# A change to a kernel

A Trainium2 kernel in raw Bass. Each change is traced through the code before it is run; then its result is given, and at the end why.

## The inputs

From the reference program:

~~~python
D_MODEL = 1024
BATCH = 1
SEQ = 512
DEPTH = 2
NORM_EPS = 1e-6
N_BUCKETS = 32
MAX_DISTANCE = 128
N_ATTN_HEADS = 8
SSM_HEADS = 8
SSM_HEAD_DIM = 64
SSM_D_INNER = SSM_HEADS * SSM_HEAD_DIM
SSM_GROUPS = 2
SSM_STATE = 128
SSM_CONV = 4
SSM_CHUNK = 128
SSM_CONV_CH = SSM_D_INNER + 2 * SSM_GROUPS * SSM_STATE
DSA_HEADS = N_ATTN_HEADS
DSA_HEAD_DIM = 64
IDX_HEADS = 4
IDX_DIM = 64
DSA_TOPK = 256
DSA_Q_BLOCK = 128
EVEN_SPLITS = (SSM_D_INNER, SSM_CONV_CH, SSM_HEADS, DSA_HEADS * DSA_HEAD_DIM, DSA_HEAD_DIM, DSA_HEAD_DIM, IDX_HEADS * IDX_DIM, IDX_DIM, IDX_HEADS)
EVEN_COLS = sum(EVEN_SPLITS)
EVEN_MIX = SSM_D_INNER + DSA_HEADS * DSA_HEAD_DIM
NSA_HEADS = N_ATTN_HEADS
NSA_KV_GROUPS = 2
NSA_HEAD_DIM = 128
NSA_KV_DIM = NSA_KV_GROUPS * NSA_HEAD_DIM
CMP_BLOCK = 32
CMP_STRIDE = 16
SEL_BLOCK = 64
SEL_TOPN = 16
WINDOW = 512
NSA_Q_BLOCK = 32
ODD_SPLITS = (NSA_HEADS * NSA_HEAD_DIM,) + (NSA_KV_DIM,) * 6 + (3 * NSA_HEADS,)
ODD_COLS = sum(ODD_SPLITS)
~~~

The reference program's inputs, by name, type and shape:

~~~text
x: float32 [1, 512, 1024]
rel_bias: float32 [32, 8]
attn_norm: float32 [2, 1024]
ffn_norm: float32 [2, 1024]
even_w_in: float32 [1, 1024, 2508]
even_conv_w: float32 [1, 4, 1024]
even_conv_b: float32 [1, 1024]
even_dt_bias: float32 [1, 8]
even_a_log: float32 [1, 8]
even_d_skip: float32 [1, 8]
even_ssm_norm: float32 [1, 512]
even_q_norm: float32 [1, 64]
even_k_norm: float32 [1, 64]
even_w_out: float32 [1, 1024, 1024]
odd_w_in: float32 [1, 1024, 2584]
odd_q_norm: float32 [1, 128]
odd_kc_norm: float32 [1, 128]
odd_ks_norm: float32 [1, 128]
odd_kw_norm: float32 [1, 128]
odd_cmp_pos_k: float32 [1, 32, 128]
odd_cmp_pos_v: float32 [1, 32, 128]
odd_cmp_k_w1: float32 [1, 4096, 128]
odd_cmp_k_w2: float32 [1, 128, 128]
odd_cmp_v_w1: float32 [1, 4096, 128]
odd_cmp_v_w2: float32 [1, 128, 128]
odd_w_out: float32 [1, 1024, 1024]
moe_router_group: float32 [2, 1024, 4]
moe_router_expert: float32 [2, 4, 1024, 8]
moe_w_gate: float32 [2, 32, 1024, 512]
moe_w_up: float32 [2, 32, 1024, 512]
moe_w_down: float32 [2, 32, 512, 1024]
~~~

## The kernel

This version passes the check below. Parts that the changes do not touch are left out, as marked.

~~~python
from contextlib import ExitStack, contextmanager
import numpy as np
import concourse.bass as bass
from concourse import mybir
F32 = mybir.dt.float32
BF16 = mybir.dt.bfloat16
I32 = mybir.dt.int32
ALU = mybir.AluOpType
ACT = mybir.ActivationFunctionType
AX = mybir.AxisListType
P = 128
SEQ, DM = 512, 1024
NT = SEQ // P
KD = DM // P
EPS = 1e-6
NEG = -1e30
CLAMP = 1e20
TAKEN = -3e38
NB, HEADS = 32, 8
# ... lines 20 to 38 left out
OG, OD = 2, 128
# ... lines 40 to 47 left out
MG, EPG = 4, 8
NE = MG * EPG
# ... lines 50 to 55 stand in the diff
NR = MG + NE
FH = FF // 2
EW = 2 * KD * FF + (FF // P) * DM
RING = 3
TRIPS = NE // RING
MORE = SEQ // CAP - 1
O_RING = 0
O_X = RING * EW
O_HT = O_X + NT * DM
O_ROWS = O_HT + KD * SEQ
# ... lines 66 to 76 left out
def wait_apart(eng, *waits):
    waits = [(sem, value if isinstance(value, int) else eng.to_reg(value)) for sem, value in waits]
    if not isinstance(waits[0][1], int):
        eng.wait_ge(waits[0][0], 1)
    for sem, value in waits:
        eng.wait_ge(sem, value)
class Chain:
    def __init__(self, eng, sem):
        self.eng, self.sem, self.n, self.term = eng, sem, 0, None
# ... lines 86 to 92 left out
    def loose(self, ins):
        self.n += 1
        ins.then_inc(self.sem, 1)
    def enter(self, i, per_trip):
        self.term, self.start, self.per = i * per_trip, self.n, per_trip
    def leave(self, trips):
        assert self.n - self.start == self.per, (self.n - self.start, self.per)
        self.n, self.term = self.start + trips * self.per, None
# ... lines 101 to 114 left out
def past(name):
    return COUNTS_ON[name][1] if name in COUNTS_ON else 0
# ... lines 117 to 119 left out
    def sb(self, name, shape, dt=F32):
        return self.ctx.enter_context(self.nc.sbuf_tensor(name, shape, dt))
# ... lines 122 to 126 left out
def bcast_rows(ap, n, parts=P):
    return bass.AP(ap.tensor, ap.offset, [[0, parts], [1, n]])
def split(ap, *dims):
    names = "abcd"[:len(dims)]
    return ap.rearrange(f"p ({' '.join(names)}) -> p {' '.join(names)}", **dict(zip(names, dims)))
def build(nc, ins, out):
    ctx = ExitStack()
    with ctx:
        ctx.enter_context(nc.allow_non_contiguous_dma(reason="small parameters, channels onto partitions"))
        env = Env(nc, ctx)
        sb, S = env.sb, env.s
        dram = lambda name, shape: nc.dram_tensor(name, shape, F32, kind="Internal").ap()
        arena = sb("arena", [P, ARENA])
        bank = [ctx.enter_context(nc.psum_tensor(f"bank{n}", [P, 512], F32)) for n in range(8)]
        def at(off, *dims):
            n = int(np.prod(dims))
            return split(arena[:, off:off + n], *dims) if len(dims) > 1 else arena[:, off:off + n]
        bias_row_d = dram("bias_row_d", [HEADS, BIAS_W])
        y_d = [dram(f"y_d{n}", [2 * NA, 512]) for n in range(2)]
        ident = sb("ident", [P, P])
# ... lines 147 to 151 left out
        score_base = sb("score_base", [P, SEQ])
        minus1 = sb("minus1", [P, 3])
        nhalf = sb("nhalf", [P, 36])
# ... lines 155 to 167 stand in the diff
        NORM = {"n0": 0, "m0n": 1, "n2": 2, "m1n": 3}
        TURN = {"n0": 0, "eo": 1, "m0n": 2, "n2": 3, "oo": 4, "m1n": 5}
        def rows_ready(eng, tag, tiles):
            eng.wait_ge(S("norm_row"), NT * NORM[tag] + tiles)
        def norm_act(act, tag, x_ready):
            for i in range(NT):
                x_ready(act, i)
                nc.scalar.activation(rows[:, i, :], xt[:, i, :], ACT.Square,
                                     accum_out=ss[:, i:i + 1]).then_inc(S("norm_sq"), 1)
# ... lines 177 to 184 left out
        def norm_row(dve, tag, i):
            dve.wait_ge(S("norm_rstd"), NT * NORM[tag] + i + 1)
            dve.wait_ge(S("gain_in"), 16 * (NORM[tag] + 1))
            nc.vector.scalar_tensor_tensor(rows[:, i, :], xt[:, i, :], rstd[:, i:i + 1], gain[:], ALU.mult,
                                           ALU.mult).then_inc(S("norm_row"), 1)
# ... lines 190 to 192 left out
        def turn_pe(pe, tag, src, ready, then=None):
            for i in range(NT + 1):
                if i == NT:
                    if then:
                        then(i - 1)
                    break
                ready(pe, i)
                for half in range(2):
                    if i >= 2:
                        pe.wait_ge(S(f"turn_out{half}"), NT * TURN[tag] + i - 1)
                    for k in range(4):
                        mm = nc.tensor.transpose(bank[(2 * i + half) % 4][:, k * P:(k + 1) * P],
                                                 src(i, 4 * half + k), ident[:])
                    mm.then_inc(S("turned"), 1)
                if then and i >= 1:
                    then(i - 1)
        def turn_evac(eng, tag, dst, i, half):
            eng.wait_ge(S("turned"), 2 * NT * TURN[tag] + 2 * i + half + 1)
            d = dst[:, 4 * half:4 * half + 4, i * P:(i + 1) * P]
            b = split(bank[(2 * i + half) % 4][:, :], 4, P)
            ins_ = nc.vector.tensor_copy(d, b) if half else nc.scalar.activation(d, b, ACT.Copy)
            ins_.then_inc(S(f"turn_out{half}"), 1)
# ... lines 215 to 221 left out
        class Attention:
# ... lines 223 to 346 left out
            def pool(self, pool):
                with pool.Fori(0, self.trips) as it:
                    for s in range(STAGES):
                        for i in range(NT):
# ... lines 351 to 378 stand in the diff
        xtok = at(e0, NT, DI)
# ... lines 380 to 395 left out
        O_EW = e0
# ... lines 397 to 404 left out
        krn = at(O_EW + 3328, NT, P)
        junk = at(O_ROWS + NT * DI, NT, DI)
# ... lines 407 to 416 stand in the diff
        conv_w = sb("conv_w", [P, TAPS, CT])
# ... lines 418 to 442 left out
        def even_sp(sp):
# ... lines 444 to 467 left out
            sp.wait_ge(S("ep_mm"), J_Q)
# ... lines 469 to 474 stand in the diff
            sp.dma_start(T, src).then_inc(S(done), 16)
        def even_pe(pe):
# ... lines 477 to 609 left out
# ... lines 610 to 616 stand in the diff
                turn_evac(act, "n0", hT, i, 0)
            for half in range(2):
                act.wait_ge(S("bias_mm"), half + 1)
                nc.scalar.activation(brow[0:HEADS, half * 512:(half + 1) * 512], bank[4 + half][0:HEADS, :],
                                     ACT.Copy).then_inc(S("brow"), 1)
# ... lines 622 to 680 left out
            for i in range(NT):
# ... lines 682 to 691 left out
                for g in range(SG):
                    nc.scalar.activation(yjunk[:, g * 256:(g + 1) * 256], y_t[:, g * 256:(g + 1) * 256], ACT.Square,
                                         accum_out=ssg[:, g:g + 1]).then_inc(S("y_sq"), 1)
# ... lines 695 to 708 left out
# ... lines 709 to 714 stand in the diff
                nonlocal steps
                steps += 1
                ins_.then_inc(S("pool_const"), 1)
            g_ = nc.gpsimd
            c(g_.memset(ident[:], 0.0)); c(g_.memset(ones[:], 1.0)); c(g_.memset(onesb[:], 1.0)); c(g_.memset(tri[:], 1.0))
# ... lines 720 to 728 stand in the diff
            c(g_.affine_select(out=ident[:], in_=ident[:], compare_op=ALU.not_equal, fill=1.0, base=0,
                               pattern=[[-1, P]], channel_multiplier=1))
# ... lines 731 to 734 left out
            c(g_.affine_select(out=score_base[:, SEQ - P:], in_=score_base[:, SEQ - P:], compare_op=ALU.is_ge, fill=NEG,
                               base=0, pattern=[[-1, P]], channel_multiplier=1))
# ... lines 737 to 775 left out
        def even_dve(dve, link):
# ... lines 777 to 825 left out
            for i in range(NT):
# ... lines 827 to 876 left out
                for g in range(SG):
                    cs = slice(g * 256, (g + 1) * 256)
                    ins_ = v_.scalar_tensor_tensor(rows_m[:, 0, i, cs], y_t[:, cs], ssg[:, g:g + 1], ssm_gain[:, cs],
# ... lines 880 to 891 left out
# ... lines 892 to 898 stand in the diff
# ... lines 899 to 903 left out
        def flat(ap):
            return ap.rearrange("p a b -> p (a b)")
        def even_weigh(a, pool, it, s, m, i):
            return nc.gpsimd.tensor_tensor(a.coef[:, m % 4, :], a.sums[:, m % 4, :], minus1[:, 0:2], ALU.pow)
        def even_finish(a, dve, link, it, s, m, i):
# ... lines 909 to 917 left out
        even_att = Attention("ea", even_branches, loop_pairs, HEADS // 4,
                             [at(RING * EW - SEQ, SEQ), at(O_XBCS, SEQ)],
# ... lines 920 to 926 stand in the diff
# ... lines 927 to 936 left out
        O_OW = 2 * EW
# ... lines 938 to 944 left out
        o_wo = [hT, ow[0]]
        o_mixT = at(O_OW + KD * 512, KD, SEQ)
# ... lines 947 to 980 left out
        def odd_pe(pe):
# ... lines 982 to 1047 left out
            pe.wait_ge(S("oq_out"), past("oq_out") + 2 * NT)
# ... lines 1049 to 1055 stand in the diff
                turn_evac(act, "n2", hT, i, 0)
            def ev(n, dst, src):
                act.wait_ge(S("op_mm"), past("op_mm") + n + 1)
                nc.scalar.activation(dst, src, ACT.Copy).then_inc(S("op_ev"), 1)
# ... lines 1060 to 1090 left out
            for half in range(2):
                for i in range(NT):
                    n = NT * half + i
                    act.wait_ge(S("oq_turned"), past("oq_turned") + n + 1)
                    nc.scalar.activation(oqT[:, 4 * half:4 * half + 4, i * P:(i + 1) * P], split(bank[2 + n % 2][:, :], 4, P),
                                         ACT.Copy, scale=qk_gain[:, 0:1]).then_inc(S("oq_out"), 1)
# ... lines 1097 to 1099 left out
            act.wait_ge(S("oss"), past("oss") + 3 * NT)
# ... lines 1101 to 1106 stand in the diff
            pool.wait_ge(S("opar_in"), past("opar_in") + 16 * 8)
            g_.tensor_scalar(qk_gain[:, 0:1], qk_gain[:, 0:1], OD ** -0.5, None, ALU.mult).then_inc(S("qscale"), 1)
# ... lines 1109 to 1123 left out
        def odd_dve(dve, link):
# ... lines 1125 to 1170 left out
            v_.tensor_tensor(kc_rows, kc_rows, kc_ss[:].unsqueeze(2).broadcast_to((NC, OG, OD)), ALU.mult).then_inc(S("kc_n"), 1)
            query_squares(1)
            scale_queries(1)
            dve.wait_ge(S("T_in1"), past("T_in1") + 16)
# ... lines 1175 to 1181 stand in the diff
            per = HPG // STAGES
# ... lines 1183 to 1217 left out
        odd_att = Attention("oa", [[o_compressed(i), o_branch(i, 0), o_branch(i, 1)] for i in range(NT)],
                            loop_heads, HEADS // STAGES,
                            [at(O_CT + n * SEQ, SEQ) for n in range(STAGES)],
                            [at(O_KROWS + n * TW, TW) for n in range(STAGES)],
# ... lines 1222 to 1239 stand in the diff
        xeT = at(m0, 4, P); m0 += 512
        hidT = at(m0, 2, P); m0 += 256
# ... lines 1242 to 1252 stand in the diff
        oh_g = at(r0, NT, MG); r0 += NT * MG
        es = at(r0, NT, EPG); r0 += NT * EPG
        oh_e = at(r0, 2, NT, EPG); r0 += 2 * NT * EPG
# ... lines 1256 to 1262 stand in the diff
        xrow = at(r0, NE); r0 += NE
# ... lines 1264 to 1267 left out
        pos = at(r0, 2 * NT); r0 += 2 * NT
        base = at(r0, 2 * NT); r0 += 2 * NT
        xbase = at(r0, 2 * NT); r0 += 2 * NT
        over = at(r0, 2 * NT); r0 += 2 * NT
        onesr = at(r0, NE); r0 += NE
        is_slot = at(r0, 2 * NT, 2, CAP); r0 += 2 * NT * P
        named = at(r0, 2 * NT, NE); r0 += 2 * NT * NE
        row_f = at(r0, NE); r0 += NE
# ... lines 1276 to 1301 stand in the diff
                    for h in range(2):
# ... lines 1303 to 1336 left out
        def rows_of_slots(dve, link, out_, src, f, missing, ready):
            dve.wait_ge(*ready)
# ... lines 1339 to 1366 stand in the diff
            pick_rows().then_inc(S(f"{t}_picked"), 1)
        def rows_out(act, t, c):
            act.wait_ge(S(f"{t}_picked"), c + 2)
            act.wait_ge(S(f"{t}_xturn"), c + 1)
            copy_picked().then_inc(S(f"{t}_rows"), 1)
# ... lines 1372 to 1402 left out
            nc.vector.tensor_tensor(hid, act_g, bank[1][:, FH:2 * FH], ALU.mult).then_inc(S(f"{t}_hid"), 1)
# ... lines 1404 to 1420 stand in the diff
            eng.wait_ge(S(f"{t}_yfree"), NE * (L + 1) + RING)
        def further(eng, t, layer, body, first=None, last=None, none=None):
            eng.wait_ge(S("m_routed"), past("m_routed") + layer + 1)
# ... lines 1424 to 1443 left out
        def moe_sp(sp, L, mixed, prev_norm, att):
# ... lines 1445 to 1448 left out
            for g in range(MG):
                sp.dma_start(router_w[L][:, :, MG + g * EPG:MG + (g + 1) * EPG],
                             ins["moe_router_expert"][L, g].rearrange("(k p) e -> p k e", p=P)).then_inc(S(f"{t}_rw"), 16)
            att.done(sp)
# ... lines 1453 to 1467 stand in the diff
                next_weights(RING * (TRIPS - 1) + u, u)
            if L == 0:
                odd_early(sp)
            def body(j):
                sp.wait_ge(S(f"{x}_step"), j * X_STEPS + 1)
                e = sp.value_load(more_i[0:1, bass.ds(j + 1, 1)], min_val=0, max_val=NE - 1)
                weights(sp, x, L, e, 0)
# ... lines 1475 to 1478 left out
        def moe_pe(pe, L):
            t, x = "m", f"mx{L}"
            pe.sem_inc(S(f"{x}_step"), 1)
            if L == 0:
                pe.sem_inc(S(f"{t}_dn"), 1)
# ... lines 1484 to 1500 stand in the diff
                    mm = nc.tensor.matmul(bank[5][:, i * NE:(i + 1) * NE], (tri_strict if j == i else onesb)[:], oh_sum[:, j, :],
# ... lines 1502 to 1504 left out
            mm.then_inc(S(f"{t}_cnt"), 1)
            pe.wait_ge(S(f"{t}_hi"), NT * (L + 1))
            pe.wait_ge(S(f"{t}_mid"), NT * (L + 1))
# ... lines 1508 to 1521 stand in the diff
                    picked(pe, t, c + 2)
                hid_turn(pe, t, c)
                down(pe, t, c, cu, u)
            per_expert(pe, L, body)
            def more(j):
                x_step(pe, x, j, X_ONES)
# ... lines 1528 to 1536 left out
                gate_up_mms(0).then_inc(S(f"{x}_step"), 1)
                x_step(pe, x, j, X_HID)
                turn_hidden().then_inc(S(f"{x}_step"), 1)
                x_step(pe, x, j, X_HT)
# ... lines 1541 to 1573 stand in the diff
                    rows_out(act, t, c + 2)
                y_out(act, t, c, u)
            per_expert(act, L, body)
            def more(j):
                x_step(act, x, j, X_SLOTS)
                copy_picked().then_inc(S(f"{x}_step"), 1)
                x_step(act, x, j, X_TURN)
                copy_x().then_inc(S(f"{x}_step"), 1)
                x_step(act, x, j, X_GU)
                nc.scalar.activation(act_g, bank[1][:, 0:FH], ACT.Silu).then_inc(S(f"{x}_step"), 1)
                x_step(act, x, j, X_DN)
                nc.scalar.activation(yb[:, 0, :], bank[3][:, :], ACT.Copy).then_inc(S(f"{x}_step"), 1)
            further(act, t, L, more, last=lambda n: wait_apart(act, (S(f"{x}_step"), n * X_STEPS + 1)),
                    none=lambda: fence(act, t, L))
            for i in range(NT):
                act.dma_start(y_rows[:, :, i, :], y_d[L].rearrange("(t k h) c -> t k (h c)", k=2, h=2)[i * P:(i + 1) * P]).then_inc(S(f"{t}_yin{i}"), 16)
# ... lines 1590 to 1600 stand in the diff
                scatter_y(t, L, e % RING, e)
# ... lines 1602 to 1610 left out
        def moe_dve(dve, L, link):
            t, x = "m", f"mx{L}"
            v_ = nc.vector
# ... lines 1614 to 1624 stand in the diff
                return ap.unsqueeze(2).broadcast_to((P, NT, n))
# ... lines 1626 to 1640 left out
            v_.tensor_tensor(small[:, 8, :], small[:, 6, :], small[:, 5, :], ALU.subtract).then_inc(S(f"{t}_d"), 1)
            for k in range(2):
                ins_ = v_.tensor_tensor(oh[:, k].rearrange("p i (g e) -> p i g e", g=MG), oh_g.unsqueeze(3).broadcast_to((P, NT, MG, EPG)),
# ... lines 1644 to 1649 stand in the diff
            link(v_.tensor_scalar(small[:, 9, :], small[:, 8, :], 1.0, None, ALU.add))
# ... lines 1651 to 1686 stand in the diff
                          (S(f"{t}_slots"), L + 1)).then_inc(S(f"{t}_slot_rows"), 1)
# ... lines 1688 to 1691 left out
            link(v_.tensor_scalar(more_i[:], more_f, float(NE - 1), None, ALU.min))
# ... lines 1693 to 1710 stand in the diff
                more_link.leave(NX)
                x_step(dve, x, j, X_G)
                nc.vector.tensor_tensor(hid, act_g, bank[1][:, FH:2 * FH], ALU.mult).then_inc(S(f"{x}_step"), 1)
# ... lines 1714 to 1743 left out
# ... lines 1744 to 1752 stand in the diff
# ... lines 1753 to 1781 left out
~~~

## The check

Each version is built for the chip and then run in the instruction-level simulator with its race detector on. The run must end, and the outputs must be finite and agree with the reference within bounds. A version can fail by a data race, a semaphore race, a deadlock, NaN or inf, wrong values, a read of memory that it has not written, or a refusal by the build. The simulator fills memory that was never written with NaN and refuses most reads of bytes that still belong to an earlier tile. The race detector takes semaphore waits and drains, with what follows from them, as order. Queue order serves between TensorE's matmuls and transposes, except in the row-tile case below; on another engine it does not order a compute instruction's write after an earlier compute instruction's read, whatever the distance. It also counts as data races, when nothing orders them, two engines on one PSUM bank and 32-partition quadrant, reads included; two matmuls from different row tiles of one tiling mode into one bank and quadrant; and two Pool instructions in which different Q7 cores both read or both write the same 16 partitions, the cores being counted from each operand's start partition. A wait on an engine's compute instruction covers its earlier compute instructions. Most reads of SBUF or PSUM bytes last written under another tensor's name are refused, padding included.

## Change 1, to the kernel above

~~~diff
--- before.py
+++ after.py
@@ -50,6 +50,7 @@
 FF = 512
 NA = 2 * SEQ
 CAP = 64
+AWAY = 1000
 NX = (NA - 1) // (CAP + 1)
 NBLK = NE + NX
 ROWS = NBLK * CAP
@@ -155,13 +156,24 @@
         iota32 = sb("iota32", [P, NE])
         row_off = sb("row_off", [P, NE])
         more_at = sb("more_at", [P, MORE])
-        first_rows = sb("first_rows", [P, CAP])
+        slots = sb("slots", [P, CAP])
         y_row = sb("y_row", [P, 2, NT])
         half_row = sb("half_row", [P, 1])
         slot_row = sb("slot_row", [P, NE + 1], I32)
         gain = sb("gain", [P, DM])
         ss = sb("ss", [P, NT])
         rstd = sb("rstd", [P, NT])
+        def half_of(ap):
+            return ap.bitcast(BF16)
+        HB = DM // 2
+        spare = [at(O_HT + n * HB, HB) for n in range(8)]
+        parts = [[half_of(spare[n]) for n in range(4)],
+                 [half_of(spare[4 + n]) for n in range(4)],
+                 [half_of(score_base[:]), half_of(at(O_ROWS, HB)), half_of(gain[:, 0:HB]), half_of(gain[:, HB:DM])]]
+        mT = at(2 * EW + 2 * KD * FF, KD, SEQ)
+        O_ROUTE = 2 * EW + KD * FF
+        rT = at(O_ROUTE, SEQ)
+        router_w = [sb(f"router_w{n}", [P, KD, NR]) for n in range(2)]
         xt = at(O_X, NT, DM)
         hT = at(O_HT, KD, SEQ)
         rows = at(O_ROWS, NT, DM)
@@ -351,28 +363,117 @@
                             self.weights_of(pool, it, s, i)
             def done(self, eng):
                 eng.wait_ge(self.sem("o"), self.after[2] + O_FIRST)
-        def outproj_pe(pe, tag, mixT, wo):
+        def route_out(i, n):
+            b, c = (bank[5], 0) if i == NT - 1 else (bank[3], i * P)
+            return b[0:NR, c:c + n * P]
+        def mix_turn_bank(i, half):
+            return bank[(2 * i + half) % 3]
+        def outproj_pe(pe, tag, mixT, wo, L):
+            nt = f"m{L}n"
             turned(pe, tag)
-            for half in range(2):
-                pe.wait_ge(S(f"{tag}_w{half}"), past(f"{tag}_w{half}") + 16)
-                for i in range(NT):
-                    n = half * NT + i
-                    if n >= 4:
-                        pe.wait_ge(S(f"{tag}_add"), past(f"{tag}_add") + n - 3)
-                    for k in range(KD):
-                        mm = nc.tensor.matmul(bank[4 + n % 4][:, :], mixT[:, k, i * P:(i + 1) * P], wo[half][:, k, :],
-                                              start=(k == 0), stop=(k == KD - 1))
-                    mm.then_inc(S(f"{tag}_mm"), 1)
-        def outproj_dve(dve, tag, next_tag):
+            def project(half, i):
+                n = half * NT + i
+                if i == 0:
+                    pe.wait_ge(S(f"{tag}_w{half}"), past(f"{tag}_w{half}") + 16)
+                if n >= 4:
+                    pe.wait_ge(S(f"{tag}_add"), past(f"{tag}_add") + n - 3)
+                for k in range(KD):
+                    mm = nc.tensor.matmul(bank[4 + n % 4][:, :], mixT[:, k, i * P:(i + 1) * P], wo[half][:, k, :],
+                                          start=(k == 0), stop=(k == KD - 1))
+                mm.then_inc(S(f"{tag}_mm"), 1)
+            def turn(i):
+                rows_ready(pe, nt, i + 1)
+                for half in range(2):
+                    if 2 * i + half >= 3:
+                        pe.wait_ge(S(f"turn_out{1 - half}"), NT * TURN[nt] + (2 * i + half - 3) // 2 + 1)
+                    for k in range(4):
+                        mm = nc.tensor.transpose(mix_turn_bank(i, half)[:, k * P:(k + 1) * P],
+                                                 rows[:, i, (4 * half + k) * P:(4 * half + k + 1) * P], ident[:])
+                    mm.then_inc(S("turned"), 1)
+            def route(i):
+                if i == 0:
+                    pe.wait_ge(S("m_rw"), past("m_rw") + 16 * 5 * (L + 1))
+                for half in range(2):
+                    pe.wait_ge(S(f"turn_out{half}"), NT * TURN[nt] + i + 1)
+                for k in range(KD):
+                    mm = nc.tensor.matmul(route_out(i, 1), router_w[L][:, k, :], mT[:, k, i * P:(i + 1) * P],
+                                          start=(k == 0), stop=(k == KD - 1))
+                if i >= NT - 2:
+                    mm.then_inc(S("m_rmm"), 1)
+            for i in range(NT):
+                project(0, i)
+            project(1, 0)
+            project(1, 1)
+            turn(0)
+            project(1, 2)
+            turn(1)
+            route(0)
+            project(1, 3)
+            turn(2)
+            route(1)
+            route(2)
+            turn(3)
+            route(3)
+            pe.wait_ge(S("m_rT"), 2 * (L + 1))
+            for i in range(NT):
+                mm = nc.tensor.transpose(bank[4][:, i * NR:(i + 1) * NR], rT[0:NR, i * P:(i + 1) * P], ident[0:NR, 0:NR])
+            mm.then_inc(S("m_lgt"), 1)
+        def outproj_act(act, tag, L):
+            nt = f"m{L}n"
+            for i in range(NT):
+                act.wait_ge(S(f"{tag}_add"), past(f"{tag}_add") + NT + i + 1)
+                nc.scalar.activation(rows[:, i, :], xt[:, i, :], ACT.Square,
+                                     accum_out=ss[:, i:i + 1]).then_inc(S("norm_sq"), 1)
+                if i >= 1:
+                    mix_turn_out(act, nt, i - 1, 0)
+                rows_ready(act, nt, i + 1)
+                nc.scalar.activation(parts[0][i], rows[:, i, :], ACT.Copy).then_inc(S("m_hi"), 1)
+                if i >= 1:
+                    middle_part(act, L, i - 1)
+            mix_turn_out(act, nt, NT - 1, 0)
+            for n, cols in enumerate((slice(0, 3 * P), slice(3 * P, 4 * P))):
+                act.wait_ge(S("m_rmm"), past("m_rmm") + 2 * L + n + 1)
+                nc.scalar.activation(rT[0:NR, cols], route_out(3 * n, 3 - 2 * n), ACT.Copy).then_inc(S("m_rT"), 1)
+            middle_part(act, L, NT - 1)
+        def outproj_dve(dve, tag, L):
+            nt = f"m{L}n"
             for half in range(2):
                 for i in range(NT):
                     n = half * NT + i
                     dve.wait_ge(S(f"{tag}_mm"), past(f"{tag}_mm") + n + 1)
                     xs = xt[:, i, half * 512:(half + 1) * 512]
                     nc.vector.tensor_tensor(xs, xs, bank[4 + n % 4][:, :], ALU.add).then_inc(S(f"{tag}_add"), 1)
-                    if half == 1 and i >= 1:
-                        norm_row(dve, next_tag, i - 1)
-            norm_row(dve, next_tag, NT - 1)
+                    if half == 1:
+                        if i >= 1:
+                            mix_turn_out(dve, nt, i - 1, 1)
+                        norm_row(dve, nt, i)
+                        if i >= 1:
+                            rest_part(dve, L, i - 1)
+                        if i == NT - 2:
+                            low_part(dve, L, 0)
+                            low_part(dve, L, 1)
+            mix_turn_out(dve, nt, NT - 1, 1)
+            low_part(dve, L, 2)
+            rest_part(dve, L, NT - 1)
+        def mix_turn_out(eng, nt, i, half):
+            eng.wait_ge(S("turned"), 2 * NT * TURN[nt] + 2 * i + half + 1)
+            d = mT[:, 4 * half:4 * half + 4, i * P:(i + 1) * P]
+            b = split(mix_turn_bank(i, half)[:, :], 4, P)
+            ins_ = nc.vector.tensor_copy(d, b) if half else nc.scalar.activation(d, b, ACT.Copy)
+            ins_.then_inc(S(f"turn_out{half}"), 1)
+        def rest_part(dve, L, i):
+            dve.wait_ge(S("m_hi"), NT * L + i + 1)
+            nc.vector.tensor_tensor(rows[:, i, :], rows[:, i, :], parts[0][i], ALU.subtract).then_inc(S("m_rest"), 1)
+        def middle_part(act, L, i):
+            act.wait_ge(S("m_rest"), NT * L + i + 1)
+            nc.scalar.activation(parts[1][i], rows[:, i, :], ACT.Copy).then_inc(S("m_mid"), 1)
+        def low_part(dve, L, i):
+            dve.wait_ge(S("m_mid"), NT * L + i + 1)
+            if i == 1:
+                dve.wait_ge(S("m_lo"), NT * L + 1)
+            if i >= 2:
+                dve.wait_ge(S("norm_row"), NT * (NORM[f"m{L}n"] + 1))
+            nc.vector.tensor_tensor(parts[2][i], rows[:, i, :], parts[1][i], ALU.subtract).then_inc(S("m_lo"), 1)
         e0 = O_RING
         T = at(e0, HEADS, TW); e0 += HEADS * TW
         xbcT = at(e0, CT, SEQ + TAPS - 1)
@@ -407,10 +508,10 @@
         kjunk = at(O_EW + 3328, NT, HD)
         tap = [at(O_ROWS + NT * DI, TAPS - 1, SEQ), at(O_QROWS, TAPS - 1, SEQ)]
         yjunk = at(O_EW + 3584, DI)
-        e_wo = [hT, at(O_EW + KD * 512, KD, 512)]
+        e_wo = [hT, at(2 * EW + KD * 512, KD, 512)]
         relu = at(O_ROWS, 2, SEQ)
         rows_m = at(O_ROWS, 2, NT, DI)
-        mixT = at(O_EW, KD, SEQ)
+        mixT = at(2 * EW, KD, SEQ)
         table = at(O_QROWS, BIAS_W)
         brow = at(O_QROWS + BIAS_W, BIAS_W)
         relb = sb("relb", [NB + 1, HEADS])
@@ -469,6 +570,8 @@
             sp.dma_start(ssm_gain, bcast_rows(ins["even_ssm_norm"][0], DI)).then_inc(S("ssm_gain_in"), 16)
             sp.wait_ge(S("ep_mm"), J_END)
             sp.dma_start(e_wo[0], ins["even_w_out"][0, :, 0:512].rearrange("(k p) c -> p k c", p=P)).then_inc(S("eo_w0"), 16)
+            sp.wait_ge(S("ssm_row"), NT)
+            sp.wait_ge(S("qk_turned"), 1)
             sp.dma_start(e_wo[1], ins["even_w_out"][0, :, 512:1024].rearrange("(k p) c -> p k c", p=P)).then_inc(S("eo_w1"), 16)
         def load_bias(sp, done):
             src = bass.AP(bias_row_d.tensor, 0, [[1, P], [BIAS_W, HEADS], [1, TW]])
@@ -610,7 +713,7 @@
             even_att.done(pe)
             pe.wait_ge(S("ssm_row"), NT)
             turn_pe(pe, "eo", lambda i, k: rows_m[:, k // 4, i, (k % 4) * P:(k % 4 + 1) * P], lambda e, i: None)
-            outproj_pe(pe, "eo", mixT, e_wo)
+            outproj_pe(pe, "eo", mixT, e_wo, 0)
         def even_act(act):
             norm_act(act, "n0", lambda e, i: e.wait_ge(S("x_in"), 16 * NT))
             for i in range(NT):
@@ -709,6 +812,7 @@
             even_att.act(act)
             for i in range(NT):
                 turn_evac(act, "eo", mixT, i, 0)
+            outproj_act(act, "eo", 0)
         def even_pool(pool):
             steps = 0
             def c(ins_):
@@ -720,9 +824,9 @@
             c(g_.memset(tri_strict[:], 1.0)); c(g_.memset(score_base[:], 0.0)); c(g_.memset(nhalf[:], -0.5))
             c(g_.memset(minus1[:], -1.0))
             c(g_.iota(iota32[:], [[1, NE]], base=0, channel_multiplier=0, allow_small_or_imprecise_dtypes=True))
-            c(g_.iota(row_off[:], [[CAP, NE]], base=0, channel_multiplier=0, allow_small_or_imprecise_dtypes=True))
+            c(g_.iota(row_off[:], [[CAP, NE]], base=AWAY, channel_multiplier=0, allow_small_or_imprecise_dtypes=True))
             c(g_.iota(more_at[:], [[CAP, MORE]], base=CAP, channel_multiplier=0, allow_small_or_imprecise_dtypes=True))
-            c(g_.iota(first_rows[:], [[1, CAP]], base=0, channel_multiplier=0, allow_small_or_imprecise_dtypes=True))
+            c(g_.iota(slots[:], [[1, CAP]], base=-AWAY, channel_multiplier=0, allow_small_or_imprecise_dtypes=True))
             c(g_.iota(y_row[:], [[2, 2], [4 * P, NT]], base=1, channel_multiplier=4, allow_small_or_imprecise_dtypes=True))
             c(g_.iota(half_row[:], [[1, 1]], base=0, channel_multiplier=1, allow_small_or_imprecise_dtypes=True))
             pool.wait_ge(S("pool_const"), steps)
@@ -892,7 +996,7 @@
             even_att.dve(dve, link)
             for i in range(NT):
                 turn_evac(dve, "eo", mixT, i, 1)
-            outproj_dve(dve, "eo", "m0n")
+            outproj_dve(dve, "eo", 0)
         @contextmanager
         def loop_pairs(eng, link=None):
             with eng.Fori(0, HEADS // 4) as it:
@@ -920,7 +1024,7 @@
                              [at(O_SCORE + n * 2 * TW, 2, TW) for n in range(STAGES)],
                              lambda it, s: flat(eqT[:, bass.ds(2 * it + s, 1), :]),
                              lambda it, s: split(arena[:, 0:HEADS * TW], HEADS // 2, 2, TW)[:, bass.ds(2 * it + s, 1), :, :],
-                             O_EW, even_weigh, even_finish)
+                             2 * EW + 2 * KD * 512, even_weigh, even_finish)
         o0 = HEADS * TW
         oqT = at(o0, HEADS, SEQ); o0 += HEADS * SEQ
         O_KROWS = o0
@@ -1049,7 +1153,7 @@
             odd_att.pe(pe)
             odd_att.done(pe)
             turn_pe(pe, "oo", lambda i, k: rows[:, i, k * P:(k + 1) * P], lambda e, i: None)
-            outproj_pe(pe, "oo", o_mixT, o_wo)
+            outproj_pe(pe, "oo", o_mixT, o_wo, 1)
         def odd_act(act):
             norm_act(act, "n2", lambda e, i: e.wait_ge(S("m_x"), 2 * i + 2))
             for i in range(NT):
@@ -1101,6 +1205,7 @@
             odd_att.act(act)
             for i in range(NT):
                 turn_evac(act, "oo", o_mixT, i, 0)
+            outproj_act(act, "oo", 1)
         def odd_pool(pool):
             g_ = nc.gpsimd
             norm_pool(pool, "n2")
@@ -1175,7 +1280,7 @@
             odd_att.dve(dve, link)
             for i in range(NT):
                 turn_evac(dve, "oo", o_mixT, i, 1)
-            outproj_dve(dve, "oo", "m1n")
+            outproj_dve(dve, "oo", 1)
         @contextmanager
         def loop_heads(eng, link=None):
             links = 2 * M + STAGES
@@ -1222,18 +1327,10 @@
                             lambda it, s: flat(oqT[:, bass.ds(2 * it + s, 1), :]),
                             lambda it, s: flat(T[:, bass.ds(2 * it + s, 1), :]),
                             o_work, odd_weigh, odd_finish, before=even_att)
-        router_w = [sb(f"router_w{n}", [P, KD, NR]) for n in range(2)]
         weight = sb("weight", [P, 2, NT])
         more_i = sb("more_i", [P, 1 + NX], I32)
         dest_f = sb("dest_f", [P, 2 * NT])
         blk_rows = sb("blk_rows", [P, CAP])
-        def half_of(ap):
-            return ap.bitcast(BF16)
-        HB = DM // 2
-        spare = [at(O_HT + n * HB, HB) for n in range(8)]
-        parts = [[half_of(gain[:, 0:HB]), half_of(gain[:, HB:DM]), half_of(score_base[:]), half_of(spare[4])],
-                 [half_of(spare[n]) for n in range(4)],
-                 [half_of(spare[5]), half_of(spare[6]), half_of(spare[7]), half_of(at(O_ROWS, HB))]]
         m0 = O_ROWS + HB
         pick = split(half_of(at(m0, NT * CAP // 2)), NT, CAP); m0 += NT * CAP // 2
         xe = at(m0, 512); m0 += 512
@@ -1242,11 +1339,12 @@
         act_g = at(m0, FH); m0 += FH
         hid = at(m0, FH); m0 += FH
         yb = at(m0, RING, 512); m0 += RING * 512
+        place = at(m0, NT, NE); m0 += NT * NE
         assert m0 <= O_ROWS + NT * DM
         y_rows = at(O_HT, 2, NT, DM)
         wgu = [at(u * EW, 2, KD, FF) for u in range(RING)]
         wd = [at(u * EW + 2 * KD * FF, FF // P, DM) for u in range(RING)]
-        r0 = 2 * EW + 2 * KD * FF
+        r0 = O_ROUTE + SEQ
         lgt = at(r0, NT, NR); r0 += NT * NR
         cand = at(r0, NT, EPG); r0 += NT * EPG
         eqs = at(r0, NT, EPG); r0 += NT * EPG
@@ -1256,7 +1354,6 @@
         prod = at(r0, 2 * NT, NE); r0 += 2 * NT * NE
         oh = at(r0, 2, NT, NE); r0 += 2 * NT * NE
         oh_sum = split(arena[:, r0:r0 + NT * NE // 2].bitcast(BF16), NT, NE); r0 += NT * NE // 2
-        before = at(r0, NT, NE); r0 += NT * NE
         load = at(r0, NE); r0 += NE
         xn = at(r0, NE); r0 += NE
         xend = at(r0, NE); r0 += NE
@@ -1276,26 +1373,22 @@
         no_row = at(r0, NE); r0 += NE
         x_slot = at(EW, 2 * NT, 2, CAP)
         x_row_f, x_no_row = at(EW + 1024, 1), at(EW + 1025, 1)
-        assert r0 <= RING * EW
+        assert r0 <= O_ROUTE + KD * FF
+        def one_weight(sp, t, layer, e, u, n):
+            src = ins[("moe_w_gate", "moe_w_up")[n]][layer, bass.ds(e, 1)].rearrange("e (h p j) f -> p (e h) (j f)", h=2, j=4)
+            sp.dma_start(wgu[u][:, n].rearrange("p (h j) f -> p h (j f)", h=2), src).then_inc(S(f"{t}_wgu{u}"), 16)
         def gate_up_weights(sp, t, layer, e, u):
-            for n, name in enumerate(("moe_w_gate", "moe_w_up")):
-                src = ins[name][layer, bass.ds(e, 1)].rearrange("e (h p j) f -> p (e h) (j f)", h=2, j=4)
-                sp.dma_start(wgu[u][:, n].rearrange("p (h j) f -> p h (j f)", h=2), src).then_inc(S(f"{t}_wgu{u}"), 16)
+            for n in range(2):
+                one_weight(sp, t, layer, e, u, n)
         def down_weights(sp, t, layer, e, u):
             src = ins["moe_w_down"][layer, bass.ds(e, 1)].rearrange("e (h p j) d -> p (e h) (j d)", h=2, j=2)
             sp.dma_start(wd[u].rearrange("p (h j) d -> p h (j d)", h=2), src).then_inc(S(f"{t}_wd{u}"), 16)
         def weights(sp, t, layer, e, u):
             gate_up_weights(sp, t, layer, e, u)
             down_weights(sp, t, layer, e, u)
-        def pick_ones(link):
-            for i in range(NT):
-                first = nc.vector.tensor_scalar(pick[:, i, :], blk_rows[:], dest_f[:, i:i + 1], None, ALU.is_equal)
-                (link if i == NT - 1 else link.loose)(first)
-            for i in range(NT):
-                both = nc.vector.scalar_tensor_tensor(pick[:, i, :], blk_rows[:], dest_f[:, NT + i:NT + i + 1],
-                                                      pick[:, i, :], ALU.is_equal, ALU.add)
-                link.loose(both) if i < NT - 1 else link(both)
-            return nc.vector.tensor_scalar(blk_rows[:], blk_rows[:], float(CAP), None, ALU.add)
+        def pick_ones(e):
+            return nc.vector.tensor_tensor(pick, place[:, :, bass.ds(e, 1)].broadcast_to((P, NT, CAP)),
+                                           slots[:].unsqueeze(1).broadcast_to((P, NT, CAP)), ALU.is_equal)
         def pick_rows():
             for part in range(3):
                 for i in range(NT):
@@ -1339,28 +1432,13 @@
             link.loose(nc.vector.tensor_scalar(missing, src, 0.5, 4.0 * NA, ALU.is_lt, ALU.mult))
             link(nc.vector.tensor_scalar(f, src, half_row[:, 0:1], None, ALU.add))
             return nc.vector.tensor_tensor(out_, f, missing, ALU.add)
-        def high_part(act, t, L, i):
-            nc.scalar.activation(parts[0][i], rows[:, i, :], ACT.Copy).then_inc(S(f"{t}_hi"), 1)
-        def middle_part(act, t, L, i):
-            if i < NT - 1:
-                act.wait_ge(S(f"{t}_rest"), (NT - 1) * L + i + 1)
-            else:
-                act.wait_ge(S(f"{t}_rest_last"), L + 1)
-            nc.scalar.activation(parts[1][i], rows[:, i, :], ACT.Copy).then_inc(S(f"{t}_mid"), 1)
-        def rest(eng, op, t, L, i):
-            eng.wait_ge(S(f"{t}_hi"), NT * L + i + 1)
-            op(rows[:, i, :], rows[:, i, :], parts[0][i],
-               ALU.subtract).then_inc(S(f"{t}_rest" if i < NT - 1 else f"{t}_rest_last"), 1)
-        def low_part(eng, op, t, L, i):
-            eng.wait_ge(S(f"{t}_mid"), NT * L + i + 1)
-            op(parts[2][i], rows[:, i, :], parts[1][i], ALU.subtract).then_inc(S(f"{t}_lo"), 1)
         (X_ONES, X_PICKED, X_SLOTS, X_ROWS, X_TURN, X_XT, X_GU, X_G, X_HID, X_HTURN, X_HT, X_DN, X_COPIED, X_Y) = range(1, 15)
         X_STEPS = 14
         def x_step(eng, x, j, step):
             eng.wait_ge(S(f"{x}_step"), j * X_STEPS + 1 + step)
-        def ones_for(dve, t, c, link):
-            wait_apart(dve, (S(f"{t}_picked"), c + 1))
-            pick_ones(link).then_inc(S(f"{t}_ones"), 1)
+        def ones_for(dve, t, c, e):
+            dve.wait_ge(S(f"{t}_picked"), c + 1)
+            pick_ones(e).then_inc(S(f"{t}_ones"), 1)
         def picked(pe, t, c):
             pe.wait_ge(S(f"{t}_ones"), c + 1)
             pe.wait_ge(S(f"{t}_rows"), c + 1)
@@ -1404,17 +1482,18 @@
         def hid_out(dve, t, c):
             dve.wait_ge(S(f"{t}_hturn"), c + 2)
             nc.vector.tensor_copy(hidT, split(bank[2][:, 0:2 * P], 2, P)).then_inc(S(f"{t}_hT"), 1)
-        def per_expert(eng, L, body, link=None):
-            with eng.Fori(0, TRIPS) as it:
-                if link:
-                    link.enter(it, 2 * NT * RING)
+        def per_expert(eng, L, body, first=None):
+            def one(e, cu, u, after):
+                body(e, e + L * NE, cu + L * uses(u), u, after)
+            for u in range(RING):
+                one(u, 0, u, 2)
+                if u == 0 and first:
+                    first()
+            with eng.Fori(1, TRIPS) as it:
                 for u in range(RING):
-                    body(it * RING + u, it * RING + u + L * NE, it + L * uses(u), u, 2)
-                if link:
-                    link.leave(TRIPS)
+                    one(it * RING + u, it, u, 2)
             for u in range(NE - RING * TRIPS):
-                e = RING * TRIPS + u
-                body(e, e + L * NE, TRIPS + L * uses(u), u, NE - 1 - e)
+                one(RING * TRIPS + u, TRIPS, u, NE - 1 - RING * TRIPS - u)
         def uses(u):
             return TRIPS + (1 if u < NE - RING * TRIPS else 0)
         def fence(eng, t, L):
@@ -1453,15 +1532,20 @@
             for u in range(2):
                 weights(sp, t, L, u, u)
             sp.wait_ge(S(f"{mixed}_add"), past(f"{mixed}_add") + 2 * NT)
-            gate_up_weights(sp, t, L, 2, 2)
-            sp.wait_ge(S(f"{t}_routed"), past("m_routed") + L + 1)
+            one_weight(sp, t, L, 2, 2, 0)
+            sp.wait_ge(S("m_rmm"), past("m_rmm") + 2 * (L + 1))
             down_weights(sp, t, L, 2, 2)
             def next_weights(c, u):
                 sp.wait_ge(S(f"{t}_gu"), c + 1 + L * NE)
                 gate_up_weights(sp, t, L, c + RING, u)
+                if u == 0 and isinstance(c, int) and c == 0:
+                    sp.wait_ge(S(f"{t}_routed"), past("m_routed") + L + 1)
+                    one_weight(sp, t, L, 2, 2, 1)
                 sp.wait_ge(S(f"{t}_dn"), c + 2 + L * NE)
                 down_weights(sp, t, L, c + RING, u)
-            with sp.Fori(0, TRIPS - 1) as it:
+            for u in range(RING):
+                next_weights(u, u)
+            with sp.Fori(1, TRIPS - 1) as it:
                 for u in range(RING):
                     next_weights(it * RING + u, u)
             for u in range(NE - RING * TRIPS):
@@ -1484,17 +1568,6 @@
                 pe.sem_inc(S(f"{t}_hturn"), 1)
                 pe.sem_inc(S(f"{t}_xturn"), 1)
                 pe.sem_inc(S(f"{t}_picked"), 1)
-            def route(i):
-                if i == 0:
-                    pe.wait_ge(S(f"{t}_rw"), past("m_rw") + 16 * 5 * (L + 1))
-                for half in range(2):
-                    pe.wait_ge(S(f"turn_out{half}"), NT * TURN[f"m{L}n"] + i + 1)
-                for k in range(KD):
-                    mm = nc.tensor.matmul(bank[4][:, i * NR:(i + 1) * NR], hT[:, k, i * P:(i + 1) * P], router_w[L][:, k, :],
-                                          start=(k == 0), stop=(k == KD - 1))
-                if i == NT - 1:
-                    mm.then_inc(S(f"{t}_rmm"), 1)
-            turn_pe(pe, f"m{L}n", lambda i, k: rows[:, i, k * P:(k + 1) * P], lambda e, i: rows_ready(e, f"m{L}n", i + 1), route)
             pe.wait_ge(S(f"{t}_oh"), past("m_oh") + L + 1)
             for i in range(NT):
                 for j in range(i + 1):
@@ -1508,14 +1581,17 @@
             pe.wait_ge(S(f"{t}_lo"), NT * (L + 1))
             picked(pe, t, L * NE)
             x_turn(pe, t, L * NE)
-            picked(pe, t, L * NE + 1)
-            pe.wait_ge(S(f"{t}_named"), L + 1)
-            for n in range(2 * NT):
-                mm = nc.tensor.matmul(bank[5][:, 0:NE], flat(is_slot[:, n]), named[:, n, :],
-                                      start=(n == 0), stop=(n == 2 * NT - 1))
-            mm.then_inc(S(f"{t}_slots"), 1)
+            def slot_names():
+                pe.wait_ge(S(f"{t}_named"), L + 1)
+                for n in range(2 * NT):
+                    mm = nc.tensor.matmul(bank[5][:, 0:NE], flat(is_slot[:, n]), named[:, n, :],
+                                          start=(n == 0), stop=(n == 2 * NT - 1))
+                mm.then_inc(S(f"{t}_slots"), 1)
             def body(e, c, cu, u, after):
                 gate_up(pe, t, c, cu, u)
+                if isinstance(c, int) and c == L * NE:
+                    picked(pe, t, c + 1)
+                    slot_names()
                 if after >= 1:
                     x_turn(pe, t, c + 1)
                 if after >= 2:
@@ -1541,33 +1617,23 @@
                 pe.wait_ge(S(f"{x}_wd0"), 16 * (j + 1))
                 down_mms(0).then_inc(S(f"{x}_step"), 1)
             further(pe, t, L, more)
-        def moe_act(act, L, x_ready):
+        def moe_act(act, L):
             t, x = "m", f"mx{L}"
             if L == 0:
                 act.sem_inc(S(f"{t}_xT"), 1)
                 act.sem_inc(S(f"{t}_y"), 1)
                 act.sem_inc(S(f"{t}_rows"), 1)
                 act.sem_inc(S(f"{t}_yfree"), RING)
-            norm_act(act, f"m{L}n", x_ready)
-            for i in range(NT):
-                turn_evac(act, f"m{L}n", hT, i, 0)
-                if i == 0:
-                    rows_ready(act, f"m{L}n", NT)
-                if i < NT - 1:
-                    high_part(act, t, L, i)
-            act.wait_ge(S(f"{t}_rmm"), past("m_rmm") + L + 1)
-            high_part(act, t, L, NT - 1)
-            for i in range(NT):
-                middle_part(act, t, L, i)
             act.wait_ge(S(f"{t}_d"), 2 * L + 1)
             nc.scalar.activation(small[:, 0:4, :], small[:, 0:4, :], ACT.Exp).then_inc(S(f"{t}_exp"), 1)
             act.wait_ge(S(f"{t}_d"), 2 * L + 2)
             nc.scalar.activation(small[:, 8, :], small[:, 8, :], ACT.Exp).then_inc(S(f"{t}_exp"), 1)
             rows_out(act, t, L * NE)
             x_out(act, t, L * NE)
-            rows_out(act, t, L * NE + 1)
             def body(e, c, cu, u, after):
                 silu(act, t, c)
+                if isinstance(c, int) and c == L * NE:
+                    rows_out(act, t, c + 1)
                 if after >= 1:
                     x_out(act, t, c + 1)
                 if after >= 2:
@@ -1590,11 +1656,6 @@
         def moe_pool(pool, L):
             t, x = "m", f"mx{L}"
             norm_pool(pool, f"m{L}n")
-            rest(pool, nc.gpsimd.tensor_tensor, t, L, NT - 1)
-            for i in range(NT):
-                if i == NT - 1:
-                    pool.wait_ge(S(f"{t}_lo"), NT * L + 1)
-                low_part(pool, nc.gpsimd.tensor_tensor, t, L, i)
             pool.wait_ge(S(f"{t}_slot_rows"), L + 1)
             for e in range(NE):
                 pool.wait_ge(S(f"{t}_y"), L * NE + e + 2)
@@ -1614,11 +1675,7 @@
             if L == 0:
                 dve.sem_inc(S(f"{t}_hid"), 1)
                 dve.sem_inc(S(f"{t}_hT"), 1)
-            for i in range(NT):
-                turn_evac(dve, f"m{L}n", hT, i, 1)
-                if i >= 1:
-                    rest(dve, v_.tensor_tensor, t, L, i - 1)
-            dve.wait_ge(S(f"{t}_rmm"), past("m_rmm") + L + 1)
+            dve.wait_ge(S("m_lgt"), L + 1)
             link(v_.tensor_copy(lgt, split(bank[4][:, 0:NT * NR], NT, NR)))
             gl_, el_ = lgt[:, :, 0:MG], lgt[:, :, MG:].rearrange("p i (g e) -> p i g e", g=MG)
             def bc(ap, n):
@@ -1644,6 +1701,13 @@
                                         oh_e[:, k].unsqueeze(2).broadcast_to((P, NT, MG, EPG)), ALU.mult)
                 link(ins_)
             v_.tensor_tensor(oh_sum, oh[:, 0], oh[:, 1], ALU.add).then_inc(S(f"{t}_oh"), 1)
+            low_part(dve, L, NT - 1)
+            dve.wait_ge(S(f"{t}_oh"), past("m_oh") + L + 1)
+            dve.wait_ge(S("m_lo"), NT * (L + 1))
+            dve.wait_ge(S(f"{t}_cnt"), past("m_cnt") + L + 1)
+            link(v_.scalar_tensor_tensor(place, oh_sum, -float(AWAY), split(bank[5][:, 0:NT * NE], NT, NE), ALU.mult, ALU.add))
+            for e in range(2):
+                ones_for(dve, t, L * NE + e, e)
             dve.wait_ge(S(f"{t}_exp"), 2 * L + 1)
             link(v_.tensor_reduce(small[:, 7, :].unsqueeze(2), small[:, 0:4, :].rearrange("p g i -> p i g"), AX.X, ALU.add))
             dve.wait_ge(S(f"{t}_exp"), 2 * L + 2)
@@ -1651,36 +1715,31 @@
             link(v_.tensor_tensor(small[:, 9, :], small[:, 9, :], small[:, 7, :], ALU.mult))
             link(v_.reciprocal(weight[:, 0, :], small[:, 9, :]))
             link(v_.tensor_tensor(weight[:, 1, :], weight[:, 0, :], small[:, 8, :], ALU.mult))
-            dve.wait_ge(S(f"{t}_cnt"), past("m_cnt") + L + 1)
-            link.loose(v_.tensor_copy(before, split(bank[5][:, 0:NT * NE], NT, NE)))
             link.loose(v_.memset(onesr, 1.0))
             link(v_.tensor_copy(load, bank[6][:, 0:NE]))
             link(v_.tensor_tensor(cmp_, load.unsqueeze(2).broadcast_to((P, NE, MORE)), more_at[:].unsqueeze(1).broadcast_to((P, NE, MORE)), ALU.is_gt))
             link(v_.tensor_reduce(xn.unsqueeze(2), cmp_, AX.X, ALU.add))
             link(v_.tensor_tensor_scan(xend, onesr, xn, 0.0, ALU.mult, ALU.add))
             link(v_.tensor_tensor(xrow, xend, xn, ALU.subtract))
-            link(v_.tensor_scalar(xrow, xrow, float(CAP), float(CAP * NE - CAP), ALU.mult, ALU.add))
+            link(v_.tensor_scalar(xrow, xrow, float(CAP), float(CAP * NE - CAP + AWAY), ALU.mult, ALU.add))
             ohf = oh.rearrange("p k i e -> p (k i) e")
             for k in range(2):
                 (link if k else link.loose)(v_.tensor_tensor(
-                    split(prod.rearrange("p a b -> p (a b)"), 2, NT, NE)[:, k], oh[:, k], before, ALU.mult))
+                    split(prod.rearrange("p a b -> p (a b)"), 2, NT, NE)[:, k], oh[:, k], place, ALU.mult))
             link(v_.tensor_reduce(pos.unsqueeze(2), prod, AX.X, ALU.add))
             for tab, o in ((row_off[:], base), (xrow, xbase)):
                 link(v_.tensor_tensor(prod, ohf, tab.unsqueeze(1).broadcast_to((P, 2 * NT, NE)), ALU.mult))
                 link(v_.tensor_reduce(o.unsqueeze(2), prod, AX.X, ALU.add))
-            link(v_.tensor_scalar(over, pos, float(CAP), None, ALU.is_ge))
+            link(v_.tensor_scalar(over, pos, float(CAP - AWAY), None, ALU.is_ge))
             link(v_.tensor_tensor(xbase, xbase, base, ALU.subtract))
             link(v_.tensor_tensor(xbase, xbase, over, ALU.mult))
             link(v_.tensor_tensor(base, pos, base, ALU.add))
-            link.loose(v_.tensor_copy(blk_rows[:], first_rows[:]))
+            link.loose(v_.tensor_scalar(blk_rows[:], slots[:], float(AWAY + NE * CAP), None, ALU.add))
             link(v_.tensor_tensor(dest_f[:], base, xbase, ALU.add))
-            dve.wait_ge(S(f"{t}_lo"), NT * L + 1)
-            for c in range(2):
-                ones_for(dve, t, L * NE + c, link)
             link.loose(v_.tensor_tensor(named, ohf, flat(y_row[:]).unsqueeze(2).broadcast_to((P, 2 * NT, NE)), ALU.mult))
             for r in range(2):
                 ins_ = v_.tensor_tensor(is_slot[:, :, r, :], pos.unsqueeze(2).broadcast_to((P, 2 * NT, CAP)),
-                                        first_rows[:].unsqueeze(1).broadcast_to((P, 2 * NT, CAP)), ALU.is_equal)
+                                        slots[:].unsqueeze(1).broadcast_to((P, 2 * NT, CAP)), ALU.is_equal)
                 if r:
                     ins_.then_inc(S(f"{t}_named"), 1)
             rows_of_slots(dve, link, slot_row[:, 0:NE], bank[5][:, 0:NE], row_f, no_row,
@@ -1693,18 +1752,20 @@
             dve.sem_inc(S(f"{t}_routed"), 1)
             def body(e, c, cu, u, after):
                 if after >= 2:
-                    ones_for(dve, t, c + 2, link)
+                    ones_for(dve, t, c + 2, e + 2)
                 hidden(dve, t, c)
                 hid_out(dve, t, c)
-            per_expert(dve, L, body, link)
+            per_expert(dve, L, body)
             more_link = Chain(dve, S(f"{x}_chain"))
             def more(j):
                 dve.wait_ge(S(f"{x}_step"), j * X_STEPS + 1)
-                more_link.enter(j, 2 * NT + 4)
+                more_link.enter(j, 5)
                 for r in range(2):
-                    more_link.loose(v_.tensor_tensor(x_slot[:, :, r, :], dest_f[:].unsqueeze(2).broadcast_to((P, 2 * NT, CAP)),
-                                                     blk_rows[:].unsqueeze(1).broadcast_to((P, 2 * NT, CAP)), ALU.is_equal))
-                pick_ones(more_link).then_inc(S(f"{x}_step"), 1)
+                    same = v_.tensor_tensor(x_slot[:, :, r, :], dest_f[:].unsqueeze(2).broadcast_to((P, 2 * NT, CAP)),
+                                            blk_rows[:].unsqueeze(1).broadcast_to((P, 2 * NT, CAP)), ALU.is_equal)
+                    (more_link if r else more_link.loose)(same)
+                more_link(v_.tensor_scalar(blk_rows[:], blk_rows[:], float(CAP), None, ALU.add))
+                v_.tensor_tensor(pick, x_slot[:, 0:NT, 0, :], x_slot[:, NT:, 0, :], ALU.add).then_inc(S(f"{x}_step"), 1)
                 x_step(dve, x, j, X_PICKED)
                 rows_of_slots(dve, more_link, slot_row[:, NE:NE + 1], bank[5][:, 0:1], x_row_f, x_no_row,
                               (S(f"{x}_step"), 1)).then_inc(S(f"{x}_step"), 1)
@@ -1744,9 +1805,9 @@
         @block.scalar
         def _(act):
             even_act(act)
-            moe_act(act, 0, lambda e, i: e.wait_ge(S("eo_add"), NT + i + 1))
+            moe_act(act, 0)
             odd_act(act)
-            moe_act(act, 1, lambda e, i: e.wait_ge(S("oo_add"), past("oo_add") + NT + i + 1))
+            moe_act(act, 1)
         @block.gpsimd
         def _(pool):
             even_pool(pool)
~~~

### Trace

1. The hunks, in order.
- `AWAY = 1000` is added, `slots` replaces `first_rows`, and `parts`, `spare` and `router_w` move up. `mT` and `rT` are new arena views, and `O_ROUTE` is the offset of `rT`.
- `outproj_pe/act/dve` absorb the norm, the turn, the router matmul and the three-part split. They use banks 0-7, `m_rmm`, `m_rT`, `m_lgt`, `m_hi`, `m_rest`, `m_mid` and `m_lo`.
- `e_wo[1]`, `mixT` and the even attention's work area move. SP gains waits on `ssm_row` and `qk_turned`.
- The iota bases shift by AWAY.
- `place` joins the rows overlay, and the routing scratch starts at `O_ROUTE + SEQ`.
- `pick_ones` becomes one compare. `per_expert` peels its first three experts, and `next_weights` peels likewise.
- The slot-2 gate, up and down loads are split. `slot_names` moves after `gate_up(0)`.
- The Pool subtractions go. The DVE routing is reordered, and `more` uses five chain steps.

2. Arena overlays. EW = 2·8·512 + 4·1024 = 12288. Relative to 2EW, even `mixT` is 0..4096, `e_wo[1]` 4096..8192, `mT` 8192..12288 and `rT` 4096..4608.
- Does `rT` destroy projection weights still in use? ACT writes it after the first `m_rmm`, which `route(2)` raises. PE issues that after `project(1, 3)`, so every projection read is covered. In the odd layer `o_mixT` is at 2EW+4096 and is covered alike.
- `one_weight(..., 0)` fills 0..4096 after `2 * NT` adds, hence after the last projection.
- `down_weights` fills `mT` after both `m_rmm` increments, the second of which ends `route(3)`.
- The up half waits for `m_routed`, after the scratch is finished.
The moved work area's size and the even fields at `O_EW` are in left-out lines, so overlap there cannot be decided.

3. Turn ring, t = 2i+half, bank t%3. At t=3 PE waits `turn_out0` for tile 0; at t=4 `turn_out1` for tile 0; at t=5 `turn_out0` for tile 1; at t=7 `turn_out0` for tile 2. Each is the evacuation of t-3. Route tiles 0-2 go to bank 3 and tile 3 to bank 5. Add n=5 read bank 5 earlier, and `turn(3)` has waited for all four norm rows, so all adds are over. ACT reads bank 3 while PE writes banks 0, 1 and 5. The transposes into bank 4 wait for both `m_rT`. A start flag clears bits, not data (the Trainium skill's PSUM page), so the finished column groups in bank 3 survive.

4. Could the interleaving deadlock?
- PE `turn(0)` needs norm row 0: add 4, Square 0, Pool rstd. It follows `project(1, 1)`, so add 5 is available too.
- DVE i=1: add 5, evacuate (0,1), norm row 1, rest 0 after `m_hi` 1.
- ACT i=1: Square 1, evacuate (0,0), hi 1, mid 0 after rest 0.
- DVE i=2: add 6 after `project(1, 2)`, evacuate (1,1), norm row 2, rest 1, low 0, low 1. Low 1 needs mid 1, which ACT reaches after hi 2, which needs only norm row 2.
- DVE i=3: add 7 needs `project(1, 3)`, behind `route(0)`, which needs both tile-0 evacuations. Those are done.
- The tail: low 3 comes after ACT's last `middle_part`, which follows the `rT` copies. PE supplies `m_rmm` without needing low 3.
No cycle.

5. The split's data order. `rest_part` overwrites a row tile that PE transposes: `mix_turn_out(dve, ..., i, 1)` waited for both halves of that tile. ACT's hi read is covered by `m_hi`. `low_part` reads what DVE's rest wrote; the path goes DVE to ACT through `m_rest` and back through `m_mid`, a semaphore order. Low 1 writes tile 0's first half after `m_lo` 1, so low 0 has finished reading. Low 2 and low 3 write `gain` after all norm rows. Parts 0 and 1 lie on hT, the first projection half, whose reads ended before the adds for which ACT waits.

6. The rows overlay: 512+128+512+512+256+256+256+1536+128 = 4096, exactly `NT * DM`, so the assert holds. `place` is the last 128 columns of tile 3; DVE waits for `m_lo` of `NT * (L + 1)` before writing it. `pick` on tile 0 follows the same wait.

7. Arithmetic. For an assigned token `place` = rank-1000, otherwise a count >= 0; `slots` = -1000..-937. Matches occur exactly for rank below 64. `pos` is rank-1000, the threshold is 64-1000, `row_off` carries +1000, and `xrow` carries +1000, which cancels in `xbase - base`. Thus `dest_f` is unchanged. `blk_rows` becomes slot + 2048, what 32 former increments gave. Exact in fp32. The compare has two SBUF inputs in one quadrant, legal for VectorE.

8. First expert handshakes, L=0. `ones_for(0)` needs picked 1, the initial increment; `ones_for(1)` needs 2, from `picked(0)`. `rows_out(0)` needs 2. PE then runs `x_turn(0)`, `gate_up(0)`, `picked(1)` with rows 2, and `slot_names`. DVE reaches `m_named` after `ones_for(1)`, and needs exp increments that ACT issues before `rows_out(0)`. DVE body 0 asks picked 3, present. `picked(2)` then gets ones 3.
SP blocks on `m_routed` after expert 3's gate and up loads; routing needs no slot-2 weights, while `gate_up(2)` does and gets them next. For L=1 the bases of ones, picked and rows grow by 32, which the constants include.

9. Peeled loops: static experts 0-2, trips 1..9 give 3..29, the tail 30 and 31 with after 1 and 0. The dynamic column reaches at most 29+2 = 31. SP: static refill of 3-5, then trips 1..8 refill 6..29, then two more.

10. `more`: loose, link, link, loose, link is five, matching `enter(j, 5)`. The linked second `x_slot` covers the first, before `blk_rows` and `pick`.

11. Bank 6. `load` is now read after ones 0 and 1 are released, while PE may run `x_turn(0)`, `gate_up(0)` and `picked(1)`. Printed expert banks are 1, 2 and 3. Which banks `pick_rows` and `x_turn` use is left out, so a collision is not shown.

12. Scratch size: about 3.2K of the 4096 elements, including 1024 for `is_slot` and 256 each for `prod`, `oh` and `named`. Room remains.

13. Weighing. No printed line gives a fault that is certain. The residual risks are a bank collision on the delayed `load` read and the even work area's new span, both resting on unseen lines. The riskiest visible access is `rest_part` overwriting rows that PE transposes, closed by `eng.wait_ge(S("turned"), ...)` in `mix_turn_out`. The forecast is a pass.

Verdict before the run: it passes the check (chance of passing: 75 in 100).

### Result

The version passed the check. It also gave the right result on a Trainium2 chip.

## Why change 1 passed

A near version failed with a data race:

~~~text
PsumBankConflict: PSUM bank conflict (core 0): PE WRITE(bank3) and the earlier Activation READ(bank3) both use PSUM bank 3, partitions 0-31, and nothing orders them: the earlier instruction is Activation instruction #228 and engine PE is only synchronized with Activation instructions through #227.
Prior Instruction I-4309 : ACT Activation wait:S[bias_mm]>=3 out=[dt.float32@arena_set+28672:[[49152, 36], [1, 384]]] in=[dt.float32@bank3_set:[[512, 36], [1, 384]], 0, 1, 0] func=ActivationFunctionType.Copy  update:S[m_rT]++1
[cut]
~~~

From that version to this one (the hunks that bear on the fault; 5 others are left out):

~~~diff
--- before.py
+++ after.py
@@ -364,4 +364,7 @@
             def done(self, eng):
                 eng.wait_ge(self.sem("o"), self.after[2] + O_FIRST)
+        def route_out(i, n):
+            b, c = (bank[5], 0) if i == NT - 1 else (bank[3], i * P)
+            return b[0:NR, c:c + n * P]
         def mix_turn_bank(i, half):
             return bank[(2 * i + half) % 3]
@@ -394,5 +397,5 @@
                     pe.wait_ge(S(f"turn_out{half}"), NT * TURN[nt] + i + 1)
                 for k in range(KD):
-                    mm = nc.tensor.matmul(bank[3][0:NR, i * P:(i + 1) * P], router_w[L][:, k, :], mT[:, k, i * P:(i + 1) * P],
+                    mm = nc.tensor.matmul(route_out(i, 1), router_w[L][:, k, :], mT[:, k, i * P:(i + 1) * P],
                                           start=(k == 0), stop=(k == KD - 1))
                 if i >= NT - 2:
@@ -431,5 +434,5 @@
             for n, cols in enumerate((slice(0, 3 * P), slice(3 * P, 4 * P))):
                 act.wait_ge(S("m_rmm"), past("m_rmm") + 2 * L + n + 1)
-                nc.scalar.activation(rT[0:NR, cols], bank[3][0:NR, cols], ACT.Copy).then_inc(S("m_rT"), 1)
+                nc.scalar.activation(rT[0:NR, cols], route_out(3 * n, 3 - 2 * n), ACT.Copy).then_inc(S("m_rT"), 1)
             middle_part(act, L, NT - 1)
         def outproj_dve(dve, tag, L):
~~~

The easiest place to break was the overlap that the split router evacuation creates. `route(2)` raises `m_rmm`, so ACT copies tiles 0-2 out of bank 3. PE goes on to `turn(3)` and `route(3)` and next waits for `m_rT` only before the transposes into bank 4.

In this version `b, c = (bank[5], 0) if i == NT - 1 else (bank[3], i * P)` sends tile 3 to bank 5. ACT issues the first copy after it has evacuated tile 3's first half from bank 0, so during that copy PE can write only banks 1 and 5. Bank 5 is free, because `turn(3)` has waited for norm row 3, which DVE issues after its last add.

The near version wrote tile 3 to `bank[3][0:NR, i * P:(i + 1) * P]`. Its message names the first copy as the reader: 384 columns of bank 3, 36 partitions, `update:S[m_rT]++1`. The PE writer is cut off; it is likely a matmul of `route(3)`. Disjoint columns gave no protection.

The deciding rule is in the check and in the Trainium skill's PSUM page: two engines on one bank and quadrant must be ordered, reads included. The message agrees. This version passed the simulator and, separately, gave the right result on a chip. The near version on a chip: not run; the PSUM page describes such a collision as a hardware error.

The trace in hindsight. Step 3 decided it: tile 3's move to bank 5, away from the bank that ACT reads, is exactly what the near version lacked. Its "ACT reads bank 3 while PE writes banks 0, 1 and 5" is false for bank 0: `mix_turn_out(act, nt, NT - 1, 0)` stands before the copies on ACT's queue and waits for that half's transposes, so only banks 1 and 5 are left.

Step 4 is false in "which needs only norm row 2". On ACT's queue Square 2 and `mix_turn_out(act, nt, i - 1, 0)` for tile 1 come first, and mid 1 also waits for `m_rest`. DVE has already supplied or passed those conditions, so the finding of no cycle stands.

The recounts agree: 4096 columns in the rows overlay, five chain steps, experts 3..29 in trips 1..9.

Steps 2 and 11 left doubts on unprinted lines, the moved even work area and the delayed `load` read of bank 6. The pass shows no failure from either in these runs. Step 12's total also rests partly on left-out sizes.

To carry over. When an evacuation is split so that one engine reads part of a PSUM bank while TensorE continues, check which bank each matmul or transpose issued before the next wait that covers that read writes; disjoint columns of one bank and quadrant do not make it safe.
